# A two-layer transformer trunk with forget-gated attention, convolution and per-layer embeddings

A Trainium2 kernel in raw Bass, and a series of changes to it. Each change is traced through the code, then its result is given.

The kernel keeps the activations `xT` on chip and runs two layers in float32r high and low halves, so a weight product in `products` is three matmuls in PSUM. SP streams weight slots into `w_raw`, whose `RAW` buffers alternate; ACT or DVE rounds a slot into the ring `w_hi` (an embedding slot into `w_ple_hi`), and Pool or DVE takes the remainder into `w_lo` (or `w_ple_lo`). The first layer walks head pairs in turns of `GROUPS` groups, in which one pair is projected while the previous pair is attended; the second layer is a gated convolution, and both end in a gated embedding tail. Each engine runs its own instruction stream, and counted semaphores such as `pj_done`, `pj_free`, `w_ready` and `x_new` order the reuse of buffers between engines. Several semaphores, such as `v_self` and `q_lo_done`, also cover an engine's own earlier instructions.

## The inputs

The reference program's inputs, by name, type and shape:

~~~text
x: float32 [1, 512, 1024]
p: float32 [2, 1, 512, 256]
attn_w_in: float32 [1, 1024, 4112]
attn_b_f: float32 [1, 16]
attn_w_out: float32 [1, 1024, 1024]
conv_w_in: float32 [1, 1024, 4096]
conv_kernel: float32 [1, 3, 1024]
conv_w_out: float32 [1, 1024, 1024]
norm_pre: float32 [2, 1024]
norm_post: float32 [2, 1024]
pe_norm: float32 [2, 1024]
pe_w_gate: float32 [2, 1024, 1024]
pe_w_proj: float32 [2, 256, 1024]
~~~

## The kernel

This version passes the check below. Parts that the changes do not touch are left out, as marked.

~~~python
from contextlib import ExitStack
import numpy as np
import concourse.bass as bass
from concourse import mybir
F32 = mybir.dt.float32
F32R = mybir.dt.float32r
ALU = mybir.AluOpType
ACT = mybir.ActivationFunctionType
P = 128
SEQ = 512
D = 1024
KT = D // P
TT = SEQ // P
HEADS = 16
DH = D // HEADS
PAIRS = HEADS // 2
PLE = 256
PLE_KT = PLE // P
TAPS = 3
EPS = 1e-6
MASKED = -1e30
RING = 4
RAW = 2
LOGIT_BUFS = 4
PT_STEP = (TT - 1) * P
PLE_STEPS = KT // 2
WIDE = 2
STEP_QKVZ = 0
TAIL_STEPS = 2 * (KT - 1) + PLE_STEPS
STEP_OUT = [STEP_QKVZ + 4 * PAIRS, STEP_QKVZ + 4 * PAIRS + TAIL_STEPS + 4 * KT]
STEP_PLE = [s + KT - 1 for s in STEP_OUT]
STEP_GATE = [s + PLE_STEPS for s in STEP_PLE]
STEP_CONV = STEP_OUT[0] + TAIL_STEPS
SLOT_QKVZ = 0
SLOT_OUT = [SLOT_QKVZ + 4 * PAIRS, SLOT_QKVZ + 4 * PAIRS + 6 * KT]
SLOT_GATE = [s + KT for s in SLOT_OUT]
SLOT_CONV = SLOT_GATE[0] + KT
SLOTS = SLOT_GATE[1] + KT
PLE_AFTER = [6, 8]
F_PART = 32
TR_BANKS = 3
SUM_IN_PSUM = 3
USE_V = 0
USE_T = -8
ACT_H = [0, 3 * KT]
ACT_U = [KT, 4 * KT]
ACT_G = [2 * KT, 5 * KT]
SCORE_AT = {0: 0, 1: 1, 2: 2, 3: 3, 6: 4, 7: 5, 8: 6, 9: 7}
TRANSPOSE_AT = {3: 0, 4: 1, 5: 2, 6: 3, 9: 4, 10: 5, 11: 6, 12: 7}
PV_AT = {8: 0, 13: 1}
SUM_AT = {9: 0, 14: 1}
WEIGHTS_AT = 2
V_AT = 14
GROUPS = 16
PLE_COPY_AT = {1: [0], 2: [1], 3: [3]}
PLE_COPY_BEHIND = {2: [2]}
P_AT = 4
NORM_AFTER = KT - 3
SQUARES_AT = {0: [0], 2: [1], 4: [2], 6: [3]}
SUMS_AT = {4: [1], 6: [2], 7: [3, 4, 5, 6, 7]}
SQUARE_BANKS = 4
TURN_0_WEIGHTS = {5: [0], 8: [1], 14: [2, 3]}
WARM = 11
LO_TILES = 2
def wait(eng, sem, count):
    if not isinstance(count, int) or count > 0:
        eng.wait_ge(sem, count)
def stream(slot):
    return slot + sum(slot > s + after for s in SLOT_OUT for after in PLE_AFTER)
def ple_stream(l, k):
    return stream(SLOT_OUT[l] + PLE_AFTER[k]) + 1
def tile_step(first, m):
    return first + m - (m > WIDE)
def trunk(nc, xT_in, pT_in, weights, f_in, b_f_in, pre_in, post_in, pe_in, taps_in, outT):
    negc_dram = nc.dram_tensor("negc_scratch", [HEADS, SEQ], F32).ap()
    ctx = ExitStack()
    with ctx:
        def sb(name, shape, dt=F32, at=ctx):
            return at.enter_context(nc.sbuf_tensor(name, shape, dt))
        def sem(name):
            return ctx.enter_context(nc.semaphore(name))
# ... lines 82 to 154 left out
        ps_pj = [ctx.enter_context(nc.psum_tensor(f"ps_pj{i}", [P, SEQ], F32)) for i in range(2)]
        ps_sc = [ctx.enter_context(nc.psum_tensor(f"ps_sc{i}", [P, SEQ], F32)) for i in range(2)]
        ps_tr = [ctx.enter_context(nc.psum_tensor(f"ps_tr{i}", [P, SEQ], F32)) for i in range(TR_BANKS)]
        ps_o = ctx.enter_context(nc.psum_tensor("ps_o", [P, SEQ], F32))
# ... lines 159 to 191 left out
        q_hi_done = sem("q_hi_done")
        q_lo_done = sem("q_lo_done")
        k_hi_done = sem("k_hi_done")
        qk_ready = sem("qk_ready")
        v_hi_done = sem("v_hi_done")
        z_tanh_done = sem("z_tanh_done")
# ... lines 198 to 219 left out
        g_scaled = sem("g_scaled")
        x_new = sem("x_new")
        v_self = sem("v_self")
        g_tanh = sem("g_tanh")
# ... lines 224 to 228 left out
        def count(c, per, m0, jj):
            return c + per * m0 + 2 * per * jj
        def halved(c, per, m0, jj):
            return (c + per * m0) // 2 + per * jj
        def tr_uses(c, m0, jj):
            return c // TR_BANKS + 9 // TR_BANKS * (m0 + 2 * jj)
        def last_step(slot):
            for l in range(2):
                for first_slot, first in ((SLOT_OUT[l], STEP_OUT[l]), (SLOT_GATE[l], STEP_GATE[l])):
                    m = slot - first_slot
                    if 0 <= m < KT:
                        return tile_step(first, m - (m == WIDE))
            return slot + (TAIL_STEPS - 2 * KT) * (slot >= SLOT_CONV)
        def parts(l, m):
            n = 2 if l == 1 and m == KT - 1 else 1
            return [slice(i * SEQ // n, (i + 1) * SEQ // n) for i in range(n)]
        def causal(pt, i):
            part = pt[:, i * P:i * P + PT_STEP * (i + 1)]
            return part.rearrange("p (k c) -> p k c", c=PT_STEP)[:, :, 0:P]
        @block.sync
        def _(sp):
            def load_slot(slot, place):
                wait(sp, w_ready, slot - RAW + 1)
                src = weights[bass.ds(slot, 1), :, :].rearrange("o p (k c) -> p (o k) c", c=P)
                sp.dma_start(w_raw[place % RAW][:], src).then_inc(w_loaded[place % RAW], 16)
            def load_bias(a, h):
                wait(sp, logit_ready, 8 * a - 8 + 4 * h + 4)
                for i in range(TT):
                    n = (i + 1) * P
                    row = negc_dram[bass.ds(2 * a + h, 1), 0:n]
                    sp.dma_start(bias[h][:, i, 0:n], row.to_broadcast([P, n])).then_inc(bias_loaded[h], 16)
            for k in range(KT):
                sp.dma_start(xT[:, k, :], xT_in[k]).then_inc(x_loaded[k], 16)
                if k == 0:
                    sp.dma_start(g_pre[:], pre_in).then_inc(g_loaded[0], 16)
                    sp.dma_start(f_raw[:], f_in).then_inc(f_loaded, 16)
                    load_slot(0, 0)
            load_slot(1, 1)
            sp.dma_start(b_f[:], b_f_in).then_inc(g_loaded[1], 16)
            load_slot(2, 2)
            load_slot(3, 3)
            sp.wait_ge(f_chain, 1)
            sp.dma_start(negc_dram, f_negc[:]).then_inc(negc_stored, 16)
            sp.wait_ge(negc_stored, 16)
            load_bias(0, 1)
            load_slot(4, 4)
            load_slot(5, 5)
            load_slot(6, 6)
            sp.dma_start(g_post[:], post_in).then_inc(g_loaded[2], 16)
            sp.dma_start(g_pe[:], pe_in).then_inc(g_loaded[3], 16)
            sp.dma_start(taps[:], taps_in).then_inc(g_loaded[4], 16)
            for slot in range(7, 10):
                load_slot(slot, slot)
            def turn(m):
                load_bias(m, 0)
                load_slot(6 + 4 * m, 6)
                load_slot(7 + 4 * m, 7)
                load_bias(m, 1)
                load_slot(8 + 4 * m, 8)
                load_slot(9 + 4 * m, 9)
            with sp.Fori(1, PAIRS) as m:
                turn(m)
            after = stream(SLOT_CONV) + RAW
            for slot in range(6 + 4 * PAIRS, after):
                load_slot(slot, slot)
                if slot == 7 + 4 * PAIRS:
                    sp.wait_ge(act_ready, ACT_U[0] + KT)
                    sp.dma_start(p_in[:], pT_in[0]).then_inc(p_loaded, 16)
            with sp.Fori(0, KT) as m:
                for j in range(4):
                    load_slot(4 * m + after + j, after + j)
            sp.wait_ge(p_ready, 1)
            sp.dma_start(p_in[:], pT_in[1]).then_inc(p_loaded, 16)
            for slot in range(after + 4 * KT, stream(SLOTS)):
                load_slot(slot, slot)
            for m in range(KT):
                for i, tokens in enumerate(parts(1, m)):
                    sp.wait_ge(x_new, 3 * KT + m + i + 1)
                    sp.dma_start(outT[m, :, tokens], xT[:, m, tokens]).then_inc(stored, 16)
            sp.wait_ge(stored, 16 * (KT + 1))
# ... lines 309 to 321 left out
            def weight_lo(slot, place):
                pool.wait_ge(w_hi_done, slot + stream(place) - place + 1)
                if place in [slot + 4 for slot in SLOT_GATE]:
                    pool.wait_ge(w_ready, stream(place))
                for k in range(0, KT, LO_TILES):
                    tiles = slice(k, k + LO_TILES)
                    last = nc.gpsimd.tensor_tensor(w_lo[place % RING][:, tiles], w_raw[stream(place) % RAW][:, tiles],
                                                   w_hi[place % RING][:, tiles], ALU.subtract)
                last.then_inc(w_ready, 1)
            def mask_rows(a, h):
                pool.wait_ge(bias_loaded[h], 64 * a + 64 * h)
                for i in range(TT):
                    diagonal = bias[h][:, i, i * P:(i + 1) * P]
                    nc.gpsimd.tensor_tensor(diagonal, diagonal, future, ALU.add).then_inc(bias_ready[h], 1)
            def turn(m):
                weight_lo(3 + 4 * m, 3)
                weight_lo(4 + 4 * m, 4)
                mask_rows(m, 0)
                weight_lo(5 + 4 * m, 5)
                weight_lo(6 + 4 * m, 6)
                mask_rows(m, 1)
# ... lines 343 to 355 left out
            def add_square(n):
                if n % KT > 0:
                    pool.wait_ge(sq_ready, n - n // KT)
                    pool.wait_ge(acc_done, n)
                    nc.gpsimd.tensor_tensor(acc[:], acc[:], sq[n % 2][:], ALU.add).then_inc(acc_done, 1)
# ... lines 361 to 372 left out
        def _(act):
            def weight_hi(slot, place):
                position = stream(place)
                act.wait_ge(w_loaded[position % RAW], 16 * (position // RAW + 1) + (16 // RAW) * (slot - place))
                if place >= RING:
                    act.wait_ge(pj_done, last_step(place - RING) + 1 + (slot - place))
                nc.scalar.copy(w_hi[place % RING][:], w_raw[position % RAW][:]).then_inc(w_hi_done, 1)
            def ple_weight_hi(l, k):
                position = ple_stream(l, k)
                act.wait_ge(w_loaded[position % RAW], 16 * (position // RAW + 1))
                nc.scalar.copy(w_ple_hi[:, k], w_raw[position % RAW][:].rearrange("p k c -> p (k c)")
                               ).then_inc(w_hi_done, 1)
            def log_exp_tables():
                nc.scalar.preload_act_table_set("natural_log_exp_and_others")
            def x_square(n):
                out = x_acc if n == 0 else ps_square[(n - 1) % SQUARE_BANKS]
                wait(act, x_sum, n - SQUARE_BANKS)
                nc.scalar.activation(out[:], xT[:, n, :], ACT.Square).then_inc(x_sq_act, 1)
            log_exp_tables()
            act.wait_ge(g_loaded[0], 16)
            for k in range(KT):
                act.wait_ge(x_loaded[k], 16)
                nc.scalar.activation(act_hi[0][:, k, :], xT[:, k, :], ACT.Copy, scale=g_pre[:, 0, k:k + 1]
                                     ).then_inc(act_hi_done, 1)
                if k == 0:
                    act.wait_ge(f_loaded, 16)
                    nc.scalar.copy(f_w[:, :, 0:F_PART], f_raw[:]).then_inc(f_hi_done, 1)
                for n in SQUARES_AT.get(k, []):
                    x_square(n)
            act.wait_ge(w_hi_done, 1)
            weight_hi(1, 1)
            for n in range(4, KT):
                x_square(n)
            def norm_scale(n, out, power=-0.5):
                act.wait_ge(ms_done, n + 1)
                nc.scalar.activation(ln_ms[:], ps_o[:], ACT.Ln, bias=EPS).then_inc(ln_done, 1)
                act.wait_ge(ln_done, n + 1)
                nc.scalar.activation(out, ln_ms[:], ACT.Exp, scale=power).then_inc(rs_ready, 1)
            def acc_round(n):
                act.wait_ge(acc_done, KT * n)
                nc.scalar.copy(acc_hi[:], acc[:]).then_inc(acc_hi_done, 1)
            def norm_keep():
                nc.scalar.activation(rs[:], ln_ms[:], ACT.Exp, scale=-0.5).then_inc(rs_kept, 1)
            act.wait_ge(f_done, 1)
            nc.scalar.copy(f_half[:], ps_sc[0][F_PART:F_PART + HEADS, :]).then_inc(f_half_done, 1)
            norm_scale(0, rs[:])
            weight_hi(2, 2)
            act.wait_ge(g_loaded[1], 16)
            act.wait_ge(f_scaled, 1)
            nc.scalar.activation(f_abs[:], f_x[1][:], ACT.Abs, bias=b_f[:]).then_inc(f_act, 1)
            act.wait_ge(f_act, 1)
            nc.scalar.activation(f_ln[:], f_abs[:], ACT.Exp, scale=-1.0).then_inc(f_act, 1)
            act.wait_ge(f_act, 2)
            nc.scalar.activation(f_ln[:], f_ln[:], ACT.Ln, bias=1.0).then_inc(f_act, 1)
            nc.scalar.preload_act_table(ACT.Tanh)
            def score_exp(u, m0, jj):
                act.wait_ge(logit_ready, count(u + 1 - 8, 8, m0, jj))
                b, n = u % LOGIT_BUFS, (u % TT + 1) * P
                nc.scalar.activation(logit[b][:, 0:n], logit[b][:, 0:n], ACT.Exp, scale=-1.0, bias=nmax[:, b:b + 1],
                                     accum_out=rsum[:, b:b + 1]).then_inc(exp_done, 1)
            def pt_round(u, m0, jj):
                n = USE_T + 9 * m0 + u
                act.wait_ge(tr_done, count(USE_T + u + 1, 9, m0, jj))
                if u % TT == 0:
                    wait(act, pv_done, count(u // TT - 2, 2, m0, jj))
                i = u % TT
                nc.scalar.copy(causal(pt_hi, i), ps_tr[n % TR_BANKS][:, 0:(i + 1) * P].rearrange("p (k c) -> p k c", c=P)
                               ).then_inc(pt_hi_done, 1)
            def head_half(h, m0, jj):
                act.wait_ge(pv_done, count(h - 1, 2, m0, jj))
                wait(act, o_free, count(h + 1 - 4, 2, m0, jj))
                own, other = slice(h * DH, h * DH + DH), slice(DH - h * DH, 2 * DH - h * DH)
                nc.scalar.copy(o_half[own, :], ps_o[other, :]).then_inc(o_half_done, 1)
            def turn(m0, jj, project, attend):
                m = m0 + 2 * jj
                b = m0 % 2
                s = STEP_QKVZ + 4 * m0
                for g in range(GROUPS):
                    if attend and g in TRANSPOSE_AT:
                        pt_round(TRANSPOSE_AT[g], m0, jj)
                    if attend and g in SCORE_AT:
                        score_exp(SCORE_AT[g], m0, jj)
                    if g == 1 and attend:
                        act.wait_ge(pj_free[(s - 1) % 2], halved(STEP_QKVZ - 1, 4, m0, jj) + 1)
                        nc.scalar.activation(z_tanh[:], scaled[1][:], ACT.Tanh, scale=0.5
                                             ).then_inc(z_tanh_done, 1)
                    if g in (4, 5) and project:
                        h = g - 4
                        act.wait_ge(pj_free[s % 2], halved(STEP_QKVZ, 4, m0, jj) + 1)
                        for r in range(2):
                            last = nc.scalar.copy(q_hi[b][h][r * DH:r * DH + DH, :], scaled[0][h * DH:h * DH + DH, :])
                        last.then_inc(q_hi_done, 1)
                    if g == 8 and project:
                        act.wait_ge(pj_free[(s + 1) % 2], halved(STEP_QKVZ + 1, 4, m0, jj) + 1)
                        for h in range(2):
                            own = slice(h * DH, h * DH + DH)
                            last = nc.scalar.copy(k_st[b][h][own, :], scaled[1][own, :])
                        last.then_inc(k_hi_done, 1)
                    if g == WEIGHTS_AT and not project:
                        weight_hi(SLOT_OUT[0] + 3, SLOT_OUT[0] + 3)
                    if g % 4 == WEIGHTS_AT and project and attend:
                        weight_hi(count(3 + g // 4, 4, m0, jj), 3 + 4 * m0 + g // 4)
                    if attend and g in SUM_AT:
                        head_half(SUM_AT[g], m0, jj)
                    if g == V_AT and project:
                        n = USE_V
                        act.wait_ge(tr_done, count(USE_V + 1, 9, m0, jj))
# ... lines 480 to 484 left out
                        last.then_inc(v_hi_done, 1)
                    if not attend:
                        for j in TURN_0_WEIGHTS.get(g, []):
                            weight_hi(3 + j, 3 + j)
                    if attend and g == GROUPS - 1:
                        act.wait_ge(u_ready, m)
                        nc.scalar.copy(act_hi[1][:, bass.ds(m - 1, 1), :], o_u[:].rearrange("p (o c) -> p o c", o=1)
# ... lines 492 to 500 left out
            def square(n, src):
                if n == 2 * KT:
                    act.wait_ge(g_scaled, WIDE + 1)
                    nc.scalar.activation(ps_wide[:], src, ACT.Square).then_inc(acc_done, 1)
                elif n % KT == 0:
                    act.wait_ge(ms_done, n // KT + 1)
                    nc.scalar.activation(acc[:], src, ACT.Square).then_inc(acc_done, 1)
                else:
                    wait(act, acc_done, n - 1)
                    nc.scalar.activation(sq[n % 2][:], src, ACT.Square).then_inc(sq_ready, 1)
            for l in range(2):
# ... lines 512 to 539 left out
                def ple_copy(m):
                    s = STEP_PLE[l] + m
                    act.wait_ge(pj_done, s + 1)
                    nc.scalar.copy(pleT[:, m, :], ps_pj[s % 2][:]).then_inc(pj_free[s % 2], 1)
                for m in range(KT):
                    act.wait_ge(x_new, 2 * KT * l + m + 1)
                    nc.scalar.activation(a_g[:, m, :], xT[:, m, :], ACT.Copy, scale=g_pe[:, l, m:m + 1]
                                         ).then_inc(act_hi_done, 1)
# ... lines 548 to 553 left out
                def gate_copy(m):
                    wait(act, g_scaled, (WIDE + 1) * l)
                    s = STEP_GATE[l] + m
                    act.wait_ge(pj_done, s + 1)
                    nc.scalar.copy(g_raw[m][:], ps_pj[s % 2][:]).then_inc(pj_free[s % 2], 1)
                def gate_weight(m):
                    if m < KT + 3 * (l == 0):
                        weight_hi(SLOT_GATE[l] + m, SLOT_GATE[l] + m)
# ... lines 562 to 566 left out
                def gate_next(m):
                    if l == 0 and m >= 0:
                        act.wait_ge(x_new, KT + m + 1)
                        nc.scalar.activation(a_h[:, m, :], xT[:, m, :], ACT.Copy, scale=g_pre[:, 1, m:m + 1]
                                             ).then_inc(act_hi_done, 1)
                        square(2 * KT + m, xT[:, m, :])
                for m in range(KT):
# ... lines 574 to 576 left out
                    for i, tokens in enumerate(parts(l, m)):
                        if m <= WIDE:
                            act.wait_ge(g_scaled, (WIDE + 1) * l + m + 1)
                        else:
                            s = tile_step(STEP_GATE[l], m) + i
                            act.wait_ge(pj_free[s % 2], s // 2 + 1)
                        nc.scalar.activation(t_b[m % 2][:, tokens], t_a[m % 2][:, tokens], ACT.Tanh, scale=0.5
                                             ).then_inc(g_tanh, 1)
                    gate_next(m - 1)
# ... lines 586 to 590 left out
                if l == 0:
# ... lines 592 to 595 left out
                    with act.Fori(0, KT) as m:
                        for j in range(4):
                            slot = SLOT_CONV + 3 + j
                            weight_hi(4 * m + slot, slot)
                        sz = STEP_CONV + 3
                        act.wait_ge(pj_free[sz % 2], sz // 2 + 1 + 2 * m)
                        nc.scalar.activation(cv_t[:], cv_z[:], ACT.Tanh, scale=0.5).then_inc(cz_tanh, 1)
                        act.wait_ge(cv_self, 6 * m + 6)
                        nc.scalar.copy(act_hi[0][:, bass.ds(m, 1), :], cv_z[:].rearrange("p (o c) -> p o c", o=1)
                                       ).then_inc(act_hi_done, 1)
        @block.vector
        def _(dve):
            for k in range(KT):
# ... lines 609 to 612 left out
                if k == 0:
                    dve.wait_ge(w_loaded[0], 16)
                    nc.vector.tensor_copy(w_hi[0][:], w_raw[0][:]).then_inc(w_hi_done, 1)
                for n in SUMS_AT.get(k, []):
                    dve.wait_ge(x_sq_act, n + 1)
                    wait(dve, x_sum, n - 1)
                    nc.vector.tensor_tensor(x_acc[:], ps_square[(n - 1) % SQUARE_BANKS][:], x_acc[:], ALU.add
                                            ).then_inc(x_sum, 1)
            dve.wait_ge(f_half_done, 1)
            nc.vector.tensor_tensor(f_x[0][:], ps_sc[0][0:HEADS, :], f_half[:], ALU.add).then_inc(f_sum, 1)
            dve.wait_ge(rs_ready, 1)
            dve.wait_ge(f_sum, 1)
            nc.vector.tensor_tensor(f_x[1][:], f_x[0][:], rs[0:HEADS, :], ALU.mult).then_inc(f_scaled, 1)
            dve.wait_ge(g_loaded[1], 16)
            dve.wait_ge(f_scaled, 1)
            nc.vector.tensor_scalar(f_min[:], f_x[1][:], b_f[:], 0.0, ALU.add, ALU.min).then_inc(f_floor, 1)
            def forget_sums():
                dve.wait_ge(f_floor, 1)
                dve.wait_ge(f_act, 3)
                nc.vector.tensor_tensor_scan(f_negc[:], f_ln[:], f_min[:], 0.0, ALU.add, ALU.subtract
                                             ).then_inc(f_chain, 1)
            def first_bias():
                dve.wait_ge(consts, 5)
                dve.wait_ge(negc_wide, 1)
                for i in range(TT):
                    n = (i + 1) * P
                    nc.vector.scalar_tensor_tensor(bias[0][:, i, 0:n], ps_negc[:, 0:n], float(D), mask[:, SEQ - n:SEQ],
                                                   ALU.mult, ALU.add).then_inc(bias_ready[0], 1)
            def score_logits(u, m0, jj):
                h, i, b, n = u // TT, u % TT, u % LOGIT_BUFS, (u % TT + 1) * P
                dve.wait_ge(sc_done, count(u + 1 - 8, 8, m0, jj))
                if i == 0:
                    dve.wait_ge(bias_ready[h], count(0, 4, m0, jj))
                if u >= LOGIT_BUFS:
                    dve.wait_ge(tr_done, count(USE_T + u - 4 + 1, 9, m0, jj))
                else:
                    wait(dve, tr_done, count(USE_T - 9 + u + 4 + 1, 9, m0, jj))
                nc.vector.memset(gap[:, b:b + 1], 0.0)
                nc.vector.tensor_tensor_reduce(out=logit[b][:, 0:n], in0=ps_sc[u % 2][:, 0:n], in1=bias[h][:, i, 0:n],
                                               scale=-1.0, scalar=3e38, op0=ALU.add, op1=ALU.min,
                                               accum_out=nmax[:, b:b + 1]).then_inc(logit_ready, 1)
            def normalise(u, m0, jj):
                b, n = u % LOGIT_BUFS, (u % TT + 1) * P
                dve.wait_ge(exp_done, count(u + 1 - 8, 8, m0, jj))
                nc.vector.reciprocal(rrec[:, b:b + 1], rsum[:, b:b + 1]).then_inc(rec_done, 1)
                dve.wait_ge(rec_done, count(u + 1 - 8, 8, m0, jj))
                nc.vector.tensor_scalar(logit[b][:, 0:n], logit[b][:, 0:n], rrec[:, b:b + 1], None, ALU.mult
                                        ).then_inc(prob_ready, 1)
            def pt_rest(u, m0, jj):
                n, i = USE_T + 9 * m0 + u, u % TT
                dve.wait_ge(pt_hi_done, count(u + 1 - 8, 8, m0, jj))
                nc.vector.tensor_tensor(causal(pt_lo, i), ps_tr[n % TR_BANKS][:, 0:(i + 1) * P].rearrange("p (k c) -> p k c", c=P),
                                        causal(pt_hi, i), ALU.subtract).then_inc(tr_free[n % TR_BANKS], 1)
            def head_sum(h, m0, jj):
                dve.wait_ge(o_half_done, count(h - 1, 2, m0, jj))
                own = slice(h * DH, h * DH + DH)
                nc.vector.tensor_tensor(o_u[own, :], ps_o[own, :], o_half[own, :], ALU.add).then_inc(o_free, 1)
            def turn(m0, jj, project, attend):
                m = m0 + 2 * jj
                b = m0 % 2
                s = STEP_QKVZ + 4 * m0
                def scale(j):
                    bank = (s + j) % 2
                    dve.wait_ge(pj_done, count(STEP_QKVZ + j + 1, 4, m0, jj))
                    nc.vector.scalar_tensor_tensor(scaled[j % 2][:], ps_pj[bank][:], DH ** -0.5 if j == 0 else 1.0,
                                                   rs[:], ALU.mult, ALU.mult).then_inc(pj_free[bank], 1)
                for g in range(GROUPS):
                    if g == 0 and attend:
                        scale(-1)
                    if g == 4 and project:
                        scale(0)
                    if g == 4 and not attend:
                        scale(1)
                        forget_sums()
                    if g == 11 and not attend:
                        first_bias()
                    if g == 8 and project and attend:
                        scale(1)
                    if g == 12 and project:
                        dve.wait_ge(q_lo_done, m + 1)
                        scale(2)
                    if attend and g in SCORE_AT:
                        score_logits(SCORE_AT[g], m0, jj)
                    if attend and g - 1 in SCORE_AT:
                        normalise(SCORE_AT[g - 1], m0, jj)
                    if attend and g in TRANSPOSE_AT:
                        pt_rest(TRANSPOSE_AT[g], m0, jj)
                    if g == 2 and attend:
                        dve.wait_ge(z_tanh_done, m)
                        nc.vector.scalar_tensor_tensor(z_silu[:], z_tanh[:], 1.0, scaled[1][:], ALU.add, ALU.mult)
                    if g in (5, 6) and project:
                        h = g - 5
                        dve.wait_ge(q_hi_done, count(h + 1, 2, m0, jj))
                        for r in range(2):
                            part = slice(h * DH, h * DH + DH)
                            last = nc.vector.tensor_tensor(q_lo[b][h][r * DH:r * DH + DH, :], scaled[0][part, :],
                                                           q_hi[b][h][part, :], ALU.subtract)
                        if h == 1:
                            last.then_inc(q_lo_done, 1)
                    if g in (9, 10) and project:
                        h = g - 9
                        dve.wait_ge(k_hi_done, m + 1)
# ... lines 715 to 717 left out
                        if h == 1:
                            last.then_inc(qk_ready, 1)
                    if attend and g - 1 in SUM_AT:
                        head_sum(SUM_AT[g - 1], m0, jj)
                    if attend and g == GROUPS - 1:
                        dve.wait_ge(o_free, count(0, 2, m0, jj))
                        nc.vector.scalar_tensor_tensor(o_u[:], o_u[:], 0.5, z_silu[:], ALU.mult, ALU.mult
                                                       ).then_inc(u_ready, 1)
                    if g == GROUPS - 1 and project:
                        n = USE_V
                        dve.wait_ge(v_hi_done, m + 1)
# ... lines 729 to 733 left out
                        last.then_inc(tr_free[n % TR_BANKS], 1)
                    if attend and g == GROUPS - 1:
                        dve.wait_ge(act_hi_done, m + KT)
                        tile = bass.ds(m - 1, 1)
# ... lines 738 to 746 left out
            def add_square(n):
                if n % KT > 0:
                    dve.wait_ge(sq_ready, n - n // KT)
                    dve.wait_ge(acc_done, n)
                    total = ps_wide if n // KT + 1 == SUM_IN_PSUM else acc
                    out = acc if n % KT == KT - 1 else total
                    nc.vector.tensor_tensor(out[:], total[:], sq[n % 2][:], ALU.add).then_inc(acc_done, 1)
            def chain(ins):
                ins.then_inc(v_self, 1)
                chained[0] += 1
                return chained[0]
            def acc_rest(n):
                dve.wait_ge(acc_hi_done, n)
                nc.vector.tensor_tensor(acc_lo[:], acc[:], acc_hi[:], ALU.subtract).then_inc(acc_lo_done, 1)
            for l in range(2):
                a_g, a_h = (act_hi[l], act_lo[l]), (act_hi[1 - l], act_lo[1 - l])
                def weight_lo(position, lo, hi):
                    dve.wait_ge(w_hi_done, position + 1)
                    dve.wait_ge(w_ready, position)
                    raw = w_raw[position % RAW][:].rearrange("p k c -> p (k c)")
                    nc.vector.tensor_tensor(lo, raw, hi, ALU.subtract).then_inc(w_ready, 1)
                def slot_lo(slot):
                    lo, hi = (w[slot % RING][:].rearrange("p k c -> p (k c)") for w in (w_lo, w_hi))
                    weight_lo(stream(slot), lo, hi)
# ... lines 771 to 785 left out
                for m in range(-1, KT + 1):
                    if 0 <= m < KT:
                        dve.wait_ge(v_self, links[m])
                        nc.vector.tensor_tensor(xT[:, m, :], xT[:, m, :], t_a[m % 2][:], ALU.add).then_inc(x_new, 1)
                    if m > 0:
                        dve.wait_ge(act_hi_done, ACT_G[l] + m)
# ... lines 792 to 799 left out
                def gate_rest(m):
                    if l == 0 and m >= 0:
                        dve.wait_ge(act_hi_done, ACT_H[1] + m + 1)
                        nc.vector.scalar_tensor_tensor(a_h[1][:, m, :], xT[:, m, :], g_pre[:, 1, m:m + 1],
                                                       a_h[0][:, m, :], ALU.mult, ALU.subtract
                                                       ).then_inc(act_ready, 1)
                        add_square(2 * KT + m)
                def gate_scale(m, i=0):
                    if m < WIDE:
                        s = STEP_GATE[l] + m
                        dve.wait_ge(pj_free[s % 2], s // 2 + 1)
                        nc.vector.tensor_tensor(t_a[m][:], g_raw[m][:], ps_o[:], ALU.mult).then_inc(g_scaled, 1)
                    elif m == WIDE:
                        dve.wait_ge(rs_kept, 2 * l + 1)
                        dve.wait_ge(wide_done, 2 * l + 2)
                        nc.vector.tensor_tensor(t_a[m % 2][:], ps_wide[:], rs[:], ALU.mult).then_inc(g_scaled, 1)
                    else:
                        s = tile_step(STEP_GATE[l], m) + i
                        tokens = parts(l, m)[i]
                        dve.wait_ge(pj_done, s + 1)
                        nc.vector.tensor_tensor(t_a[m % 2][:, tokens], ps_pj[s % 2][:, tokens], rs[:, tokens],
                                                ALU.mult).then_inc(pj_free[s % 2], 1)
                gate_scale(0)
                for m in range(KT):
                    whole = len(parts(l, m)) == 1
                    if m == 0:
                        gate_scale(1)
                    elif m > 1 and whole:
                        gate_scale(m)
                    gate_rest(m - 2)
                    ple = pleT[:, m, :] if m < PLE_STEPS else ps_ple[m - PLE_STEPS][:]
                    gated = t_a[m % 2] if m < PLE_STEPS else ps_ple[m - PLE_STEPS]
                    for i, tokens in enumerate(parts(l, m)):
                        if not whole:
                            gate_scale(m, i)
                        dve.wait_ge(g_tanh, KT * l + m + i + 1)
                        link = chain(nc.vector.scalar_tensor_tensor(gated[:, tokens], t_b[m % 2][:, tokens], 1.0,
                                                                    ple[:, tokens], ALU.add, ALU.mult))
                        dve.wait_ge(v_self, link)
                        nc.vector.scalar_tensor_tensor(xT[:, m, tokens], gated[:, tokens], 0.5, xT[:, m, tokens],
                                                       ALU.mult, ALU.add).then_inc(x_new, 1)
                gate_rest(KT - 2)
                gate_rest(KT - 1)
                if l == 1:
                    continue
                acc_rest(2)
# ... lines 846 to 887 left out
        def _(pe):
            def products(bank, place, a, ks, first, last, w=None, tokens=slice(0, SEQ)):
                for k in ks:
                    w_h = w_hi[place % RING][:, k, :] if w is None else w[k][0]
                    w_l = w_lo[place % RING][:, k, :] if w is None else w[k][1]
                    out = bank[:, tokens]
                    nc.tensor.matmul(out, w_h, a[0][:, k, tokens], start=k == first, stop=False)
                    nc.tensor.matmul(out, w_h, a[1][:, k, tokens], start=False, stop=False)
                    end = nc.tensor.matmul(out, w_l, a[0][:, k, tokens], start=False, stop=k == last)
                return end
            act0, act1 = (act_hi[0], act_lo[0]), (act_hi[1], act_lo[1])
            def transposes(n, tiles):
                for t, tile in enumerate(tiles):
                    last = nc.tensor.transpose(ps_tr[n % TR_BANKS][:, t * P:(t + 1) * P], tile, ident[:])
                last.then_inc(tr_done, 1)
            def norm_mean(n):
                pe.wait_ge(acc_done, KT * n)
                nc.tensor.matmul(ps_o[:], mean_f[:], acc[:], start=True, stop=True).then_inc(ms_done, 1)
            def split_mean(n):
                pe.wait_ge(mean_rounded, 1)
                pe.wait_ge(acc_lo_done, n)
                nc.tensor.matmul(ps_o[:], mean_r[:], acc_hi[:], start=True, stop=False)
                nc.tensor.matmul(ps_o[:], mean_r[:], acc_lo[:], start=False, stop=True).then_inc(ms_done, 1)
            def first_hi(j, ks):
                pe.wait_ge(w_hi_done, SLOT_QKVZ + j + 1)
                for k in ks:
                    w = w_hi[(SLOT_QKVZ + j) % RING][:, k, :]
                    bank = ps_pj[(STEP_QKVZ + j) % 2]
                    nc.tensor.matmul(bank[:], w, act_hi[0][:, k, :], start=k == 0, stop=False)
                    nc.tensor.matmul(bank[:], w, act_lo[0][:, k, :], start=False, stop=False)
            def first_lo(j):
                pe.wait_ge(w_ready, SLOT_QKVZ + j + 1)
                for k in range(KT):
                    end = nc.tensor.matmul(ps_pj[(STEP_QKVZ + j) % 2][:], w_lo[(SLOT_QKVZ + j) % RING][:, k, :],
                                           act_hi[0][:, k, :], start=False, stop=k == KT - 1)
                end.then_inc(pj_done, 1)
            pe.wait_ge(consts, 3)
            for _ in range(WARM):
                nc.tensor.matmul(ps_pj[1][:, 0:P], mean_f[:], mean_f[:], start=True, stop=True)
            pe.wait_ge(f_ready, 1)
            for k in range(KT):
                pe.wait_ge(act_ready, k + 1)
                nc.tensor.matmul(ps_sc[0][0:2 * F_PART, :], f_w[:, k, :], act_hi[0][:, k, :], start=k == 0, stop=False)
                end = nc.tensor.matmul(ps_sc[0][0:2 * F_PART, :], f_w[:, k, :], act_lo[0][:, k, :], start=False,
                                       stop=k == KT - 1)
                if k == KT - 1:
                    end.then_inc(f_done, 1)
                first_hi(0, [k])
            first_hi(1, range(KT))
            pe.wait_ge(x_sum, KT - 1)
            nc.tensor.matmul(ps_o[:], mean_f[:], x_acc[:], start=True, stop=True).then_inc(ms_done, 1)
            first_lo(0)
            first_lo(1)
            pe.wait_ge(pj_free[0], 1)
            first_hi(2, range(KT))
            pe.wait_ge(f_chain, 1)
            nc.tensor.matmul(ps_negc[:], mean_f[0:1, :], f_negc[0:1, :], start=True, stop=True).then_inc(negc_wide, 1)
            first_lo(2)
            pe.wait_ge(pj_free[1], 1)
            first_hi(3, range(KT))
            pe.wait_ge(pj_free[0], 2)
            transposes(USE_V, [scaled[0][:, t * P:(t + 1) * P] for t in range(TT)])
            first_lo(3)
            def turn(m0, jj, project, attend):
                b = m0 % 2
                for g in range(GROUPS):
                    j = g // 4
                    s = STEP_QKVZ + 4 * m0 + j
                    if attend and g in TRANSPOSE_AT:
                        u = TRANSPOSE_AT[g]
                        pe.wait_ge(prob_ready, count(u + 1 - 8, 8, m0, jj))
                        wait(pe, tr_free[(USE_T + u) % TR_BANKS], tr_uses(USE_T + u, m0, jj))
                        transposes(USE_T + u, [logit[u % LOGIT_BUFS][:, k * P:(k + 1) * P] for k in range(u % TT + 1)])
                    if g == V_AT and project:
                        sv = STEP_QKVZ + 4 * m0 + 2
                        pe.wait_ge(pj_free[sv % 2], halved(STEP_QKVZ + 2, 4, m0, jj) + 1)
                        wait(pe, tr_free[USE_V % TR_BANKS], tr_uses(USE_V, m0, jj))
                        transposes(USE_V, [scaled[0][:, t * P:(t + 1) * P] for t in range(TT)])
                    if attend and g in SCORE_AT:
                        u = SCORE_AT[g]
                        h, i = u // TT, u % TT
                        if g == 0:
                            pe.wait_ge(qk_ready, count(0, 1, m0, jj))
                        if m0 == 1 and g == 0:
                            pe.wait_ge(f_sum, 1)
# ... lines 973 to 976 left out
                        nc.tensor.matmul(ps_sc[u % 2][:, keys], q_lo[1 - b][h][:, queries], k_st[1 - b][h][:, keys],
                                         start=False, stop=True).then_inc(sc_done, 1)
                    if project:
                        if g % 4 == 0:
                            pe.wait_ge(w_ready, count(SLOT_QKVZ + j + 1, 4, m0, jj))
# ... lines 982 to 984 left out
                        if g % 4 == 3:
                            end.then_inc(pj_done, 1)
                    elif not project and g < 2 * (KT - 1):
                        j, k = g // (KT - 1), g % (KT - 1)
                        s = STEP_OUT[0] + j
# ... lines 990 to 994 left out
                        products(ps_pj[s % 2], SLOT_OUT[0] + j, act1, [k], 0, KT - 1)
                    if attend and g in PV_AT:
                        h = PV_AT[g]
                        n = USE_T + 4 * h + 3
# ... lines 999 to 1012 left out
            def weights_ready(slot, more=0):
                pe.wait_ge(w_ready, stream(slot) + 1 + more)
# ... lines 1015 to 1060 left out
                def ple_tile(bank, m):
                    w = [(w_ple_hi[:, k, m * P:(m + 1) * P], w_ple_lo[:, k, m * P:(m + 1) * P])
                         for k in range(PLE_KT)]
                    for k in range(PLE_KT):
                        if m == NORM_AFTER and k == 1:
                            norm_mean(3 * l + 1)
                        end = products(bank, 0, (p_hi, p_lo), [k], 0, PLE_KT - 1, w)
                    return end
# ... lines 1069 to 1081 left out
                    def conv_steps(m, js):
                        for j in js:
                            s, slot = STEP_CONV + j, SLOT_CONV + j
                            weights_ready(slot, 4 * m)
                            pe.wait_ge(pj_free[s % 2], 2 * m + s // 2)
                            end = products(ps_pj[s % 2], slot, act1, range(KT), 0, KT - 1)
                            end.then_inc(pj_done, 1)
# ... lines 1089 to 1091 left out
def slots(w):
    n = w.shape[1] // P
    return w.reshape(KT, P, n, P).transpose(2, 1, 0, 3).reshape(n, P, D)
# ... lines 1095 to 1105 left out
def kernel(**inputs):
# ... lines 1107 to 1125 left out
    args = [nc.dram_tensor(name, v.shape, mybir.dt.from_np(v.dtype), kind="ExternalInput").ap()
            for name, v in arrays.items()]
    out = nc.dram_tensor("out_0", (KT, P, SEQ), F32, kind="ExternalOutput").ap()
# ... lines 1129 to 1132 left out
~~~

## The check

Each version is built for the chip and then run in the instruction-level simulator with its race detector on. The run must end, and the outputs must be finite and agree with the reference within bounds. A version can fail by a data race (a PSUM bank conflict among them), a semaphore race, a deadlock, NaN or inf, wrong values, a read of memory that it has not written, or a refusal by the build. The simulator fills memory that was never written with NaN and refuses most reads of bytes that still belong to an earlier tile.

## Change 1, to the kernel above

~~~diff
--- before.py
+++ after.py
@@ -56,10 +56,10 @@
 PLE_COPY_BEHIND = {2: [2]}
 P_AT = 4
 NORM_AFTER = KT - 3
-SQUARES_AT = {0: [0], 2: [1], 4: [2], 6: [3]}
+SQUARES_AT = {0: [0], 1: [1], 3: [2], 5: [3]}
 SUMS_AT = {4: [1], 6: [2], 7: [3, 4, 5, 6, 7]}
 SQUARE_BANKS = 4
-TURN_0_WEIGHTS = {5: [0], 8: [1], 14: [2, 3]}
+TURN_0_WEIGHTS = {8: [1], 14: [2, 3]}
 WARM = 11
 LO_TILES = 2
 def wait(eng, sem, count):
@@ -262,6 +262,7 @@
                 if k == 0:
                     sp.dma_start(g_pre[:], pre_in).then_inc(g_loaded[0], 16)
                     sp.dma_start(f_raw[:], f_in).then_inc(f_loaded, 16)
+                if k == 1:
                     load_slot(0, 0)
             load_slot(1, 1)
             sp.dma_start(b_f[:], b_f_in).then_inc(g_loaded[1], 16)
@@ -269,10 +270,10 @@
             load_slot(3, 3)
             sp.wait_ge(f_chain, 1)
             sp.dma_start(negc_dram, f_negc[:]).then_inc(negc_stored, 16)
+            load_slot(4, 4)
+            load_slot(5, 5)
             sp.wait_ge(negc_stored, 16)
             load_bias(0, 1)
-            load_slot(4, 4)
-            load_slot(5, 5)
             load_slot(6, 6)
             sp.dma_start(g_post[:], post_in).then_inc(g_loaded[2], 16)
             sp.dma_start(g_pe[:], pe_in).then_inc(g_loaded[3], 16)
@@ -424,6 +425,7 @@
             nc.scalar.activation(f_ln[:], f_abs[:], ACT.Exp, scale=-1.0).then_inc(f_act, 1)
             act.wait_ge(f_act, 2)
             nc.scalar.activation(f_ln[:], f_ln[:], ACT.Ln, bias=1.0).then_inc(f_act, 1)
+            weight_hi(3, 3)
             nc.scalar.preload_act_table(ACT.Tanh)
             def score_exp(u, m0, jj):
                 act.wait_ge(logit_ready, count(u + 1 - 8, 8, m0, jj))
@@ -633,6 +635,7 @@
                                              ).then_inc(f_chain, 1)
             def first_bias():
                 dve.wait_ge(consts, 5)
+                dve.wait_ge(qk_ready, 1)
                 dve.wait_ge(negc_wide, 1)
                 for i in range(TT):
                     n = (i + 1) * P
@@ -684,11 +687,14 @@
                     if g == 4 and not attend:
                         scale(1)
                         forget_sums()
+                    if g == 7 and not attend:
+                        dve.wait_ge(q_lo_done, 1)
+                        scale(2)
                     if g == 11 and not attend:
                         first_bias()
                     if g == 8 and project and attend:
                         scale(1)
-                    if g == 12 and project:
+                    if g == 12 and project and attend:
                         dve.wait_ge(q_lo_done, m + 1)
                         scale(2)
                     if attend and g in SCORE_AT:
@@ -824,7 +830,10 @@
                     whole = len(parts(l, m)) == 1
                     if m == 0:
                         gate_scale(1)
-                    elif m > 1 and whole:
+                    elif m == WIDE:
+                        gate_scale(m)
+                        gate_scale(m + 1)
+                    elif m > WIDE + 1 and whole:
                         gate_scale(m)
                     gate_rest(m - 2)
                     ple = pleT[:, m, :] if m < PLE_STEPS else ps_ple[m - PLE_STEPS][:]
@@ -932,7 +941,7 @@
                                        stop=k == KT - 1)
                 if k == KT - 1:
                     end.then_inc(f_done, 1)
-                first_hi(0, [k])
+                first_hi(0, {0: [], 1: [0, 1]}.get(k, [k]))
             first_hi(1, range(KT))
             pe.wait_ge(x_sum, KT - 1)
             nc.tensor.matmul(ps_o[:], mean_f[:], x_acc[:], start=True, stop=True).then_inc(ms_done, 1)
~~~

The change reorders the opening loads, squares and first_hi(0) products, moves turn 0's weight_hi(3, 3) and scale(2) earlier, adds a qk_ready wait, and calls gate_scale(m + 1) at m == WIDE. Two things are to be checked: whether first_hi(0, ...) opens ps_pj[0] with k = 0 and covers every k once, and whether tile 1's reads of t_a[1] are ordered before gate_scale(m + 1) writes it.

At `k == 0` the list is empty and `first_hi` issues only its wait on `w_hi_done`. At `k == 1` it takes 0 and 1, and each later k takes itself. Index 0 comes first with `start=k == 0`, 0 to 7 occur once each, and `act_ready` at 2 covers the first pair. That place holds.

Tile 1's closing `scalar_tensor_tensor` reads `gated`, which is `t_a[1]`, and posts `x_new`. The `v_self` wait before it covers DVE's ops up to the one in front. In the next iteration `gate_scale(2)` awaits `rs_kept` and `wide_done`, then `gate_scale(3)` writes `t_a[3 % 2]` after `pj_done` 46 in layer 0. Step 45 uses `ps_pj[1]`, which ACT's `gate_copy(0)` released. None of these counts is tile 1's `x_new`: ACT awaits that in `gate_next(1)`, behind tile 2's Tanh, and DVE's next `v_self` wait follows this write. The write races with the read.

The vector queue is in order and `gate_scale(2)` lies between, but program order is no semaphore wait, and the race detector demands one.

Verdict: it fails with a data race.

Result: the version failed with a data race.

~~~text
RaceCondition: Single-core race (core 0)
WRITE(t_a1) without proper synchronization with prior op READ(t_a1) which is DVE instruction #593, but this WRITE is only synchronized with DVE instructions through #592.
Prior Instruction I-2172 : DVE TensorScalarPtr wait:S[v_self]>=10 out=[dt.float32@xT_set+512:[[4096, 128], [1, 512]]] in=[dt.float32@t_a1_set:[[512, 128], [1, 512]], 0.5, dt.float32@xT_set+512:[[4096, 128], [1, 512]]] op0=AluOpType.mult reverse0=False op1=AluOpType.add reverse1=False apply_transpose=False is_tensor_scalar_addr=False is_scalar_tensor_tensor=True is_tensor_tensor_scan=False negate_second_output=False  update:S[x_new]++1
[cut]
~~~

## Change 2, to the kernel above

~~~diff
--- before.py
+++ after.py
@@ -56,10 +56,10 @@
 PLE_COPY_BEHIND = {2: [2]}
 P_AT = 4
 NORM_AFTER = KT - 3
-SQUARES_AT = {0: [0], 2: [1], 4: [2], 6: [3]}
+SQUARES_AT = {0: [0], 1: [1], 3: [2], 5: [3]}
 SUMS_AT = {4: [1], 6: [2], 7: [3, 4, 5, 6, 7]}
 SQUARE_BANKS = 4
-TURN_0_WEIGHTS = {5: [0], 8: [1], 14: [2, 3]}
+TURN_0_WEIGHTS = {8: [1], 14: [2, 3]}
 WARM = 11
 LO_TILES = 2
 def wait(eng, sem, count):
@@ -262,6 +262,7 @@
                 if k == 0:
                     sp.dma_start(g_pre[:], pre_in).then_inc(g_loaded[0], 16)
                     sp.dma_start(f_raw[:], f_in).then_inc(f_loaded, 16)
+                if k == 1:
                     load_slot(0, 0)
             load_slot(1, 1)
             sp.dma_start(b_f[:], b_f_in).then_inc(g_loaded[1], 16)
@@ -269,10 +270,10 @@
             load_slot(3, 3)
             sp.wait_ge(f_chain, 1)
             sp.dma_start(negc_dram, f_negc[:]).then_inc(negc_stored, 16)
+            load_slot(4, 4)
+            load_slot(5, 5)
             sp.wait_ge(negc_stored, 16)
             load_bias(0, 1)
-            load_slot(4, 4)
-            load_slot(5, 5)
             load_slot(6, 6)
             sp.dma_start(g_post[:], post_in).then_inc(g_loaded[2], 16)
             sp.dma_start(g_pe[:], pe_in).then_inc(g_loaded[3], 16)
@@ -424,6 +425,7 @@
             nc.scalar.activation(f_ln[:], f_abs[:], ACT.Exp, scale=-1.0).then_inc(f_act, 1)
             act.wait_ge(f_act, 2)
             nc.scalar.activation(f_ln[:], f_ln[:], ACT.Ln, bias=1.0).then_inc(f_act, 1)
+            weight_hi(3, 3)
             nc.scalar.preload_act_table(ACT.Tanh)
             def score_exp(u, m0, jj):
                 act.wait_ge(logit_ready, count(u + 1 - 8, 8, m0, jj))
@@ -633,6 +635,7 @@
                                              ).then_inc(f_chain, 1)
             def first_bias():
                 dve.wait_ge(consts, 5)
+                dve.wait_ge(qk_ready, 1)
                 dve.wait_ge(negc_wide, 1)
                 for i in range(TT):
                     n = (i + 1) * P
@@ -684,11 +687,14 @@
                     if g == 4 and not attend:
                         scale(1)
                         forget_sums()
+                    if g == 7 and not attend:
+                        dve.wait_ge(q_lo_done, 1)
+                        scale(2)
                     if g == 11 and not attend:
                         first_bias()
                     if g == 8 and project and attend:
                         scale(1)
-                    if g == 12 and project:
+                    if g == 12 and project and attend:
                         dve.wait_ge(q_lo_done, m + 1)
                         scale(2)
                     if attend and g in SCORE_AT:
@@ -824,7 +830,11 @@
                     whole = len(parts(l, m)) == 1
                     if m == 0:
                         gate_scale(1)
-                    elif m > 1 and whole:
+                    elif m == WIDE:
+                        gate_scale(m)
+                        dve.wait_ge(x_new, 2 * KT * l + KT + m)
+                        gate_scale(m + 1)
+                    elif m > WIDE + 1 and whole:
                         gate_scale(m)
                     gate_rest(m - 2)
                     ple = pleT[:, m, :] if m < PLE_STEPS else ps_ple[m - PLE_STEPS][:]
@@ -932,7 +942,7 @@
                                        stop=k == KT - 1)
                 if k == KT - 1:
                     end.then_inc(f_done, 1)
-                first_hi(0, [k])
+                first_hi(0, {0: [], 1: [0, 1]}.get(k, [k]))
             first_hi(1, range(KT))
             pe.wait_ge(x_sum, KT - 1)
             nc.tensor.matmul(ps_o[:], mean_f[:], x_acc[:], start=True, stop=True).then_inc(ms_done, 1)
~~~

The change reorders the opening loads, squares and products, advances turn 0's weight_hi(3, 3) and scale(2), adds a qk_ready wait, and calls gate_scale(m + 1) at m == WIDE after an x_new wait. Two things are to be checked: whether that x_new count is reachable and covers tile 1's last read of t_a[1], and whether turn 0's reads of scaled[1] are ordered before scale(-1) rewrites it.

Before the gate loop of layer 0 the eight additions of `t_a[m % 2]` into `xT` post `x_new` 8 times, and gate tiles 0 and 1 post once each. With `m` at 2, the wait is `2 * KT * l + KT + m`: 10 in layer 0, and 26 in layer 1, after layer 0's 16. All those increments belong to vector instructions queued ahead of the wait, so it is reachable. The tenth is posted by tile 1's closing `scalar_tensor_tensor`, the last read of `t_a[1]`; the Tanh's read is covered by `g_tanh`. ACT's next Tanh needs `gate_scale(2)`, which also stands ahead. `gate_scale(3)` therefore writes a finished buffer.

At `g == 8` ACT copies `scaled[1]` and posts `k_hi_done`, awaited at `g` 9 and 10. DVE's own reads there end in `qk_ready` 1. `first_bias` awaits it at `g == 11`, ahead of turn 1's `scale(-1)`. The earlier `scale(2)` writes `scaled[0]` after `q_lo_done` 1, behind the `q_hi_done` waits. Later turns that project also attend and keep `scale(2)` at `g == 12`, behind the key reads.

Verdict: it passes the check.

Result: the version passed the check.

## Change 3, on top of change 2

~~~diff
--- before.py
+++ after.py
@@ -830,11 +830,7 @@
                     whole = len(parts(l, m)) == 1
                     if m == 0:
                         gate_scale(1)
-                    elif m == WIDE:
-                        gate_scale(m)
-                        dve.wait_ge(x_new, 2 * KT * l + KT + m)
-                        gate_scale(m + 1)
-                    elif m > WIDE + 1 and whole:
+                    elif m > 1 and whole:
                         gate_scale(m)
                     gate_rest(m - 2)
                     ple = pleT[:, m, :] if m < PLE_STEPS else ps_ple[m - PLE_STEPS][:]
@@ -942,7 +938,7 @@
                                        stop=k == KT - 1)
                 if k == KT - 1:
                     end.then_inc(f_done, 1)
-                first_hi(0, {0: [], 1: [0, 1]}.get(k, [k]))
+                first_hi(0, [k])
             first_hi(1, range(KT))
             pe.wait_ge(x_sum, KT - 1)
             nc.tensor.matmul(ps_o[:], mean_f[:], x_acc[:], start=True, stop=True).then_inc(ms_done, 1)
~~~

The change makes each gate tile past the first two call gate_scale(m) in its own iteration, without the x_new wait, and lets first_hi(0, [k]) run at every k again. Two things are to be checked: whether the last reads of t_a[m % 2] are ordered before gate_scale(m) rewrites it, and whether w_hi_done can reach 1 for first_hi(0, [0]) with load_slot(0, 0) issued at k == 1.

`t_a[m % 2]` was last used by tile `m - 2`. ACT's Tanh reads it, and DVE awaits `g_tanh` for that tile in iteration `m - 2`. For tiles below `PLE_STEPS` the closing `scalar_tensor_tensor` also reads it as `gated`. Iteration `m - 1` then queues its chained op and stops at `dve.wait_ge(v_self, link)`. That op stands behind the closing read in VectorE's queue, which the Trainium skill's page "PSUM — Partial Sum Buffer" calls strict FIFO, and the race detector, as its message to change 1 shows, takes a count that a compute instruction posts as covering its engine's compute instructions through that one, so this count covers the read. Iteration `m` calls `gate_scale(m)` after that wait. With `gate_scale(3)` back in iteration 3, tile 2's link covers tile 1's read, so no `x_new` wait is needed.

SP issues tile 0, `g_pre`, `f_raw`, tile 1 and then `load_slot(0, 0)`, whose `w_ready` count is -1 and is skipped by `wait`. No wait stands before it. DVE at `k == 0` awaits `w_loaded[0]` at 16, copies `w_hi[0]` and posts `w_hi_done` 1. Neither the load nor the copy needs the PE, so `first_hi(0, [0])` is released, opening `ps_pj[0]` with `start`.

Verdict: it passes the check.

Result: the version passed the check.

## Change 4, on top of change 2

~~~diff
--- before.py
+++ after.py
@@ -56,10 +56,10 @@
 PLE_COPY_BEHIND = {2: [2]}
 P_AT = 4
 NORM_AFTER = KT - 3
-SQUARES_AT = {0: [0], 1: [1], 3: [2], 5: [3]}
+SQUARES_AT = {0: [0], 2: [1], 4: [2], 6: [3]}
 SUMS_AT = {4: [1], 6: [2], 7: [3, 4, 5, 6, 7]}
 SQUARE_BANKS = 4
-TURN_0_WEIGHTS = {8: [1], 14: [2, 3]}
+TURN_0_WEIGHTS = {5: [0], 8: [1], 14: [2, 3]}
 WARM = 11
 LO_TILES = 2
 def wait(eng, sem, count):
~~~

The change puts the squares back at k = 0, 2, 4 and 6, and adds entry 5: [0] to TURN_0_WEIGHTS, beside the weight_hi(3, 3) issued before the Tanh preload. Two things are to be checked: whether w_raw[1] holds slot 3 whenever weight_hi(3, 3) copies it into w_hi[3], and whether each w_hi_done count awaited by weight_lo stands for the slot it names.

`weight_hi(3, 3)` awaits `w_loaded[1]` at 32 and copies `w_raw[1]` into `w_hi[3]`; place 3 is below `RING`, so it has no `pj_done` wait. ACT issues it before the Tanh preload, and entry `5: [0]` issues it again at `g == 5`. The load count stays satisfied. Between the copies ACT awaits `pj_free[0]` at 1, which `scale(0)` posts after `first_lo(0)`; nothing in that path depends on the first copy, and ACT does not await `w_hi_done` there. The second write of `w_hi[3]` is unordered against the first.

`w_raw[1]` is no safer: `load_slot(5, 5)` refills it once `w_ready` is 4, which follows the first copy's remainder, and the second copy does not hold it back.

The counts slip too. The first copy posts `w_hi_done` 4 and the second 5, yet `weight_lo` for slot 4 awaits 5, before `weight_hi(4, 4)` at `g == 8` has filled `w_hi[0]`. The double write is met first: it conflicts as the second copy runs, needs no refill, and count 5 appears only when that copy completes.

Verdict: it fails with a data race.

Result: the version failed with a data race.

~~~text
RaceCondition: Single-core race (core 0)
WRITE(w_hi3) without proper synchronization with prior op WRITE(w_hi3) which is Activation instruction #26, but this WRITE is only synchronized with Activation instructions through #24.
Prior Instruction I-587 : ACT TensorCopy wait:S[w_loaded1]>=32 out=[dt.float32r@w_hi3_set:[[1024, 128], [1, 1024]]] in=[dt.float32@w_raw1_set:[[1024, 128], [1, 1024]]]  update:S[w_hi_done]++1
Current Instruction I-596 : ACT TensorCopy wait:S[w_loaded1]>=32 out=[dt.float32r@w_hi3_set:[[1024, 128], [1, 1024]]] in=[dt.float32@w_raw1_set:[[1024, 128], [1, 1024]]]  update:S[w_hi_done]++1
~~~
